# A change to a kernel

A Trainium2 kernel in Tile for eight cores. Each change is traced through the code before it is run; then its result is given, and at the end why.

## The inputs

From the reference program:

~~~python
D_MODEL = 1024
BATCH = 1
SEQ = 4096
DEPTH = 1
CHUNK = 64
N_LEFT_CHUNKS = 8
BAND = (N_LEFT_CHUNKS + 1) * CHUNK
MIX_WIDTH = D_MODEL
ATTN_WIDTH = MIX_WIDTH // 2
HEAD_DIM = 64
N_HEADS = ATTN_WIDTH // HEAD_DIM
REL_CLIP = 256
POOL_WIDTH = MIX_WIDTH - ATTN_WIDTH
POOL_WINDOWS = (2, 4, 8, 16)
N_POOL_GROUPS = len(POOL_WINDOWS)
POOL_GROUP = POOL_WIDTH // N_POOL_GROUPS
IN_WIDTH = 3 * ATTN_WIDTH + POOL_WIDTH + MIX_WIDTH
EPS = 1e-6
NEG_INF = -1e30
kernel_name = "hybrid_chunk_attn_pool_block"
_drawn_inputs = setup_float32
def setup_float32(seed: int = 0) -> dict:
    key = jax.random.key(0)
    ks = jax.random.split(key, 12)
    f32 = jnp.float32
    x = jax.random.normal(ks[0], (BATCH, SEQ, D_MODEL), f32)
    c = jax.random.normal(ks[1], (BATCH, D_MODEL), f32)
    norm_g = 1.0 + 0.02 * jax.random.normal(ks[2], (DEPTH, D_MODEL), f32)
    w_ada = 0.5 * D_MODEL ** -0.5 * jax.random.normal(ks[3], (DEPTH, D_MODEL, 3 * D_MODEL), f32)
    b_ada = 0.02 * jax.random.normal(ks[4], (DEPTH, 3 * D_MODEL), f32)
    w_in = D_MODEL ** -0.5 * jax.random.normal(ks[5], (DEPTH, D_MODEL, IN_WIDTH), f32)
    q_norm_g = 1.0 + 0.02 * jax.random.normal(ks[6], (DEPTH, HEAD_DIM), f32)
    k_norm_g = 1.0 + 0.02 * jax.random.normal(ks[7], (DEPTH, HEAD_DIM), f32)
    rel_bias = 0.5 * jax.random.normal(ks[8], (DEPTH, N_HEADS, 2 * REL_CLIP + 1), f32)
    w_pool = POOL_GROUP ** -0.5 * jax.random.normal(ks[9], (DEPTH, N_POOL_GROUPS, POOL_GROUP, POOL_GROUP), f32)
    pool_scale = 1.0 + 0.02 * jax.random.normal(ks[10], (DEPTH, POOL_WIDTH), f32)
    w_out = MIX_WIDTH ** -0.5 * jax.random.normal(ks[11], (DEPTH, MIX_WIDTH, D_MODEL), f32)
    return {"x": x, "c": c, "norm_g": norm_g, "w_ada": w_ada, "b_ada": b_ada,
            "w_in": w_in, "q_norm_g": q_norm_g, "k_norm_g": k_norm_g,
            "rel_bias": rel_bias, "w_pool": w_pool, "pool_scale": pool_scale,
            "w_out": w_out}
def setup_float32(seed=0):
    import zlib
    import numpy as np
    out = dict(_drawn_inputs(seed))
    spreads = {}
    factors = {'norm_g': 7.117,
     'b_ada': 3.612,
     'q_norm_g': 8.0,
     'k_norm_g': 8.0,
     'rel_bias': 6.399,
     'pool_scale': 8.0}
    for name, (base, spread) in spreads.items():
        noise = np.random.default_rng([zlib.crc32(name.encode()), seed]).standard_normal(out[name].shape)
        drawn = base * np.exp(spread * noise) if base else spread * noise
        out[name] = __import__('jax').numpy.asarray(drawn.astype(out[name].dtype))
    for name, factor in factors.items():
        out[name] = (out[name] * factor).astype(out[name].dtype)
    return out
def setup_inputs():
    return {k: jnp.asarray(v).astype(jnp.bfloat16) for k, v in setup_float32(0).items()}
~~~

## The kernel

This version passes the check below.

~~~python
import ml_dtypes
import numpy as np
import concourse.bass as bass
from concourse import mybir
from concourse.libnrt import (
    PhysicalAddress,
    get_dma_mask_from_physical,
    logical_to_physical_core_id,
)
from concourse.masks import make_identity
BF = mybir.dt.bfloat16
F32 = mybir.dt.float32
ACT = mybir.ActivationFunctionType
ALU = mybir.AluOpType
AX = mybir.AxisListType
POOL = mybir.EngineType.Pool
SP = mybir.EngineType.SP
N_ARMS = 512
WINDOWS = (2, 4, 8, 16)
EPS = 1e-6
MASKED = -1e30
def input_shard_spec():
    every = ("core_a", "core_b", "hbm")
    return {
        "x": (None, every, None),
        "w_ada": (None, None, every),
        "b_ada": (None, every),
    }
def _band_tables():
    s = np.arange(128)[:, None]
    t = np.arange(128)[None, :]
    t16 = np.arange(16)[None, :]
    body = np.zeros((128, 4, 128), np.float32)
    first = np.zeros((128, 4, 128), np.float32)
    prev = np.zeros((128, 4, 16), np.float32)
    for g, w in enumerate(WINDOWS):
        inside = (s <= t) & (s > t - w)
        body[:, g] = inside / w - (s == t)
        first[:, g] = inside / np.minimum(t + 1, w) - (s == t)
        prev[:, g] = ((s - 128) > (t16 - w)) / w
    flat = lambda a: a.reshape(128, -1)
    ordinary = np.concatenate([flat(body), flat(prev), np.zeros((128, 2))], axis=1)
    rank0 = np.concatenate(
        [flat(first), flat(prev) * 0, np.full((128, 2), MASKED)], axis=1
    )
    per_rank = np.stack([rank0] + [ordinary] * 7)
    return per_rank.astype(ml_dtypes.bfloat16), ordinary.astype(ml_dtypes.bfloat16)
def _targets(arm):
    rank = arm.logical % 8
    base = arm.logical - rank
    phys = [
        logical_to_physical_core_id(base + r, arm.node_id_4 & 1, trn_type="TRN2")
        for r in range(8)
    ]
    return rank, phys
def _engines(phys, src, dst):
    return get_dma_mask_from_physical(phys[src], phys[dst])
def kernel(tc, ins, outs):
    nc = tc.nc
    out = outs[0]
    x, w_in, w_out = ins["x"], ins["w_in"], ins["w_out"]
    per_rank_np, ordinary_np = _band_tables()
    per_rank_tab = nc.inline_tensor(per_rank_np, name="band_first")
    ordinary_tab = nc.inline_tensor(ordinary_np, name="band_rest")
    gate_dram = nc.dram_tensor("gate_row", [8, 128], F32)
    ext_dram = nc.dram_tensor("bias_ext", [8, 768], BF)
    recv = [nc.dram_tensor(f"recv{i}", [8, 128, 1024], BF) for i in range(4)]
    arm_phys = [logical_to_physical_core_id(r, 0, trn_type="TRN2") for r in range(8)]
    into0 = sum(bin(_engines(arm_phys, r, 0)).count("1") for r in range(1, 8))
    from contextlib import ExitStack
    with ExitStack() as es:
        cst = es.enter_context(tc.tile_pool(name="cst", bufs=1))
        big = es.enter_context(tc.tile_pool(name="big", bufs=1))
        wk = es.enter_context(tc.tile_pool(name="wk", bufs=2))
        sm = es.enter_context(tc.tile_pool(name="sm", bufs=4))
        att = es.enter_context(tc.tile_pool(name="att", bufs=3))
        ps = es.enter_context(tc.psum_pool(name="ps", bufs=1))
        def bank(b, shape=(128, 512), dt=F32):
            return ps.tile(list(shape), dt, name=f"bank{b}", offset=2048 * b)
        TR, PV = 4, 5
        fil_turn = [0]
        def filt():
            fil_turn[0] ^= 1
            return bank(6 + fil_turn[0])
        ident = cst.tile([128, 128], BF, name="ident")
        ident_f = cst.tile([24, 24], F32, name="ident_f")
        flip = cst.tile([128, 128], BF, name="flip")
        warm = cst.tile([128, 512], BF, name="warm")
        c_rows = cst.tile([8, 128], BF, name="c_rows")
        g_rows = cst.tile([8, 128], BF, name="g_rows")
        stage = cst.tile([8, 128], BF, name="stage")
        cz = cst.tile([128, 8, 9], BF, name="cz")
        gcol = cst.tile([128, 8], F32, name="gcol")
        flag = cst.tile([128, 1], F32, name="flag")
        cols = cst.tile([128, 8], F32, name="cols")
        wada = cst.tile([128, 8, 384], BF, name="wada")
        bada = cst.tile([3, 128], BF, name="bada")
        modrow = cst.tile([3, 128], F32, name="modrow")
        every = cst.tile([24, 128], F32, name="every")
        eps_t = cst.tile([128, 1], F32, name="eps_t")
        modc = cst.tile([128, 16], F32, name="modc")
        G = cst.tile([128, 8], F32, name="G")
        qg = cst.tile([128, 1], F32, name="qg")
        gate_b = cst.tile([128, 1024], F32, name="gate_b")
        bandF = cst.tile([128, 578], BF, name="bandF")
        bandR = cst.tile([128, 578], BF, name="bandR")
        ext = cst.tile([8, 768], BF, name="ext")
        rb = cst.tile([8, 513], BF, name="rb")
        wpool = cst.tile([128, 4, 128], BF, name="wpool")
        xt = big.tile([128, 4, 1024], BF, name="xt")
        hT = big.tile([128, 8, 512], BF, name="hT")
        win = big.tile([128, 8, 3072], BF, name="win")
        wout = big.tile([128, 8, 1024], BF, name="wout")
        kvo = big.tile([128, 2, 4, 512], BF, name="kvo")
        kvh = big.tile([128, 2, 4, 512], BF, name="kvh")
        qz = big.tile([128, 4, 2, 512], BF, name="qz")
        szT = big.tile([128, 8, 512], BF, name="szT")
        u = big.tile([128, 4, 512], BF, name="u")
        uh = big.tile([128, 512], BF, name="uh")
        yT = big.tile([128, 8, 512], BF, name="yT")
        bias = big.tile([128, 8, 640], BF, name="bias")
        kTo, vo = kvo[:, 0], kvo[:, 1]
        kTh, vh = kvh[:, 0], kvh[:, 1]
        es.enter_context(tc.manual_schedule())
        nc.scalar.dma_start(out=c_rows[:], in_=ins["c"][0].rearrange("(a p) -> a p", p=128))
        nc.scalar.dma_start(out=bada[:], in_=ins["b_ada"][0].rearrange("(a p) -> a p", p=128))
        nc.scalar.dma_start(out=g_rows[:], in_=ins["norm_g"][0].rearrange("(a p) -> a p", p=128))
        nc.scalar.dma_start(out=rb[:], in_=ins["rel_bias"][0])
        for half in range(2):
            nc.sync.dma_start(out=wada[:, half * 4:half * 4 + 4, :], in_=ins["w_ada"][0, half * 512:half * 512 + 512].rearrange("(k p) c -> p k c", p=128))
        for i in range(4):
            nc.sync.dma_start(out=xt[:, i, :], in_=x[0, i * 128:(i + 1) * 128, :])
        def load_win(c0, k, n, w=512):
            nc.sync.dma_start(
                out=win[:, k:k + n, c0:c0 + w],
                in_=w_in[0, k * 128:(k + n) * 128, c0:c0 + w].rearrange("(k p) c -> p k c", p=128),
            )
        load_win(512, 0, 2)
        nc.vector.memset(warm[:], 0.0)
        nc.vector.memset(eps_t[:], EPS)
        nc.vector.memset(cz[:], 0.0)
        nc.vector.memset(uh[:], 0.0)
        warm_act = sm.tile([128, 1], F32, name="ss")
        nc.scalar.activation(out=warm_act[:], in_=eps_t[:], func=ACT.Sqrt)
        make_identity(nc, ident[:])
        nc.gpsimd.memset(ident_f[:], 0.0)
        make_identity(nc, ident_f[:], nomemset=True)
        shared = [every[:], kvh[:], uh[:]] + [r[:, :, :] for r in recv]
        cc = es.enter_context(
            tc.collective(replica_groups=[list(range(8))], shared_outs=shared, sems=10)
        )
        s_mod, s_kv, s_u = cc.sems[0], cc.sems[1], cc.sems[2]
        s_out = cc.sems[3:10]
        nc.gpsimd.memset(qz[64:128, :, 0, :], 0.0)
        nc.gpsimd.memset(qz[0:64, :, 1, :], 0.0)
        def spin(n):
            w = bank(7)
            for _ in range(n):
                nc.tensor.matmul(w[:], lhsT=warm[:, 0:128], rhs=warm[:], start=True, stop=True)
        spin(6)
        pc = bank(4, (128, 1024), BF)
        nc.tensor.transpose(pc[:, 0:8], c_rows[:], ident[0:8, 0:8])
        for j in range(3):
            nc.vector.tensor_copy(out=cz[:, :, 4 * j], in_=pc[:, 0:8])
        spin(2)
        pm = bank(5)
        for k in range(8):
            for j in range(3):
                nc.tensor.matmul(pm[0:3, 0:128], lhsT=cz[:, k, 3 * j:3 * j + 3], rhs=wada[:, k, j * 128:(j + 1) * 128], start=k == 0 and j == 0, stop=k == 7 and j == 2)
        def rms_stats(i, eng):
            ss = sm.tile([128, 1], F32, name="ss2")
            junk = wk.tile([128, 1024], BF, name="junk", tag="jk")
            if eng == "act":
                nc.scalar.activation(out=junk[:], in_=xt[:, i, :], func=ACT.Square, accum_out=ss[:])
            else:
                nc.vector.tensor_tensor_reduce(out=junk[:], in0=xt[:, i, :], in1=xt[:, i, :], scale=1.0, scalar=0.0, op0=ALU.mult, op1=ALU.add, accum_out=ss[:])
            return ss
        def rms_root(ss):
            sd = sm.tile([128, 1], F32, name="sd")
            nc.scalar.activation(out=sd[:], in_=ss[:], func=ACT.Sqrt, scale=1.0 / 1024, bias=eps_t[:])
            return sd
        def rms_apply(i, sd):
            rs = sm.tile([128, 1], F32, name="rs")
            nc.vector.reciprocal(out=rs[:], in_=sd[:])
            xi = wk.tile([128, 1024], BF, name="xn", tag="xo", bufs=4)
            nc.vector.tensor_scalar(out=xi[:], in0=xt[:, i, :], scalar1=rs[:], scalar2=None, op0=ALU.mult)
            return xi
        xT = [bank(b, (128, 2, 512), BF) for b in range(4)]
        def rms_turn(i, xi):
            for k in range(8):
                nc.tensor.transpose(xT[k // 2][:, k % 2, i * 128:(i + 1) * 128], xi[:, k * 128:(k + 1) * 128], ident[:])
        sd0 = rms_root(rms_stats(0, "act"))
        nc.vector.tensor_tensor(out=modrow[:], in0=pm[0:3, 0:128], in1=bada[:], op=ALU.add)
        nc.vector.memset(win[0:1, 2, 512:513], 0.0)
        inc = cc.remote_dma_broadcast_einops(every[:], modrow[:], remote_sem=s_mod, repeat="R p f -> S (R p) f")
        load_win(512, 2, 2)
        load_win(512, 4, 2)
        load_win(512, 6, 2)
        pg = bank(4, (128, 1024), BF)
        nc.tensor.transpose(pg[:, 0:8], g_rows[:], ident[0:8, 0:8])
        ss1 = rms_stats(1, "dve")
        ss2 = rms_stats(2, "act")
        sd1 = rms_root(ss1)
        sd2 = rms_root(ss2)
        spin(2)
        rms_turn(0, rms_apply(0, sd0))
        rms_turn(1, rms_apply(1, sd1))
        nc.vector.tensor_copy(out=gcol[:], in_=pg[:, 0:8])
        sd3 = rms_root(rms_stats(3, "act"))
        rms_turn(2, rms_apply(2, sd2))
        xi = rms_apply(3, sd3)
        cc.wait_inc(s_mod, inc, acquire=[every[:]])
        pmc = bank(5)
        nc.tensor.transpose(pmc[:, 0:24], every[:], ident_f[:])
        nc.vector.scalar_tensor_tensor(out=G[:], in0=pmc[:, 8:16], scalar=1.0, in1=gcol[:], op0=ALU.add, op1=ALU.mult)
        nc.vector.tensor_copy(out=modc[:], in_=pmc[:, 0:16])
        rms_turn(3, xi)
        for k in range(8):
            src = xT[k // 2][:, k % 2, :]
            if k in (2, 3, 6, 7):
                nc.scalar.activation(out=hT[:, k, :], in_=src, func=ACT.Identity, scale=G[:, k:k + 1], bias=modc[:, k:k + 1])
            else:
                nc.vector.tensor_scalar(out=hT[:, k, :], in0=src, scalar1=G[:, k:k + 1], scalar2=modc[:, k:k + 1], op0=ALU.mult, op1=ALU.add)
        nc.sync.dma_start(out=gate_dram[:, :], in_=every[16:24, :])
        for k in range(0, 8, 4):
            load_win(1024, k, 4)
        nc.sync.dma_start(out=stage[0:4, :], in_=ins["pool_scale"][0].rearrange("(a p) -> a p", p=128))
        for row, name in ((4, "q_norm_g"), (5, "k_norm_g")):
            for half in range(2):
                nc.sync.dma_start(out=stage[row:row + 1, half * 64:(half + 1) * 64], in_=ins[name][:, :])
        nc.gpsimd.memset(flip[:], 0.0)
        nc.gpsimd.affine_select(out=flip[:], in_=flip[:], compare_op=ALU.not_equal, fill=1.0, base=-127, pattern=[[1, 128]], channel_multiplier=1)
        nc.gpsimd.tensor_copy(out=ext[:, 0:383], in_=rb[:, 0:1].to_broadcast([8, 383]))
        nc.gpsimd.tensor_copy(out=ext[:, 383:767], in_=rb[:, 0:384])
        nc.gpsimd.memset(ext[:, 767:768], 0.0)
        nc.sync.dma_start(out=ext_dram[:, :], in_=ext[:])
        for k in range(0, 8, 4):
            load_win(0, k, 4)
        pid = nc.sync.partition_id()
        nc.sync.dma_start(out=bandF[:], in_=per_rank_tab[bass.ds(pid, 1), :, :].rearrange("a p c -> (a p) c"))
        nc.sync.dma_start(out=bias[:], in_=bass.AP(ext_dram, 0, [[1, 128], [768, 8], [1, 640]]))
        for k in range(0, 8, 4):
            load_win(1536, k, 4)
        nc.sync.dma_start(out=gate_b[:], in_=bass.AP(gate_dram, 0, [[0, 128], [1, 1024]]))
        for k in range(0, 8, 4):
            load_win(2048, k, 4)
        def rows_to_cols(b, n, reverse, ms=range(4)):
            if not reverse:
                tp = bank(b, (128, 1024), BF)
                for m in ms:
                    nc.tensor.transpose(tp[:, m * 128:(m + 1) * 128], n[:, m * 128:(m + 1) * 128], ident[:])
                return tp
            tp = bank(b)
            for m in ms:
                nc.tensor.matmul(tp[:, m * 128:(m + 1) * 128], lhsT=n[:, m * 128:(m + 1) * 128], rhs=flip[:], start=True, stop=True)
            return tp
        def proj_rows(ps, i, c0, ks=range(8)):
            for k in ks:
                nc.tensor.matmul(ps, lhsT=hT[:, k, i * 128:(i + 1) * 128], rhs=win[:, k, c0:c0 + 512], start=k == 0, stop=k == 7)
        def norm_square(ps):
            sq = wk.tile([128, 512], F32, name="sq", tag="jk")
            nc.scalar.activation(out=sq[:], in_=ps, func=ACT.Square)
            return sq
        def norm_stats(sq):
            ss = sm.tile([128, 8], F32, name="hss")
            nc.vector.tensor_reduce(out=ss[:], in_=sq[:].rearrange("p (h d) -> p h d", d=64), axis=AX.X, op=ALU.add)
            sd = sm.tile([128, 8], F32, name="hsd")
            nc.scalar.activation(out=sd[:], in_=ss[:], func=ACT.Sqrt, scale=1.0 / 64, bias=eps_t[:])
            return sd
        def norm_apply(ps, sd):
            rs = sm.tile([128, 8], F32, name="hrs")
            nc.vector.reciprocal(out=rs[:], in_=sd[:])
            n = wk.tile([128, 512], BF, name="hn")
            nc.vector.tensor_tensor(
                out=n[:].rearrange("p (h d) -> p h d", d=64),
                in0=ps.rearrange("p (h d) -> p h d", d=64),
                in1=rs[:].unsqueeze(2).to_broadcast([128, 8, 64]),
                op=ALU.mult,
            )
            return n
        kp = [bank(4 + i) for i in range(4)]
        for k in range(8):
            for i in range(4):
                nc.tensor.matmul(kp[i][:], lhsT=hT[:, k, i * 128:(i + 1) * 128], rhs=win[:, k, 512:1024], start=k == 0, stop=k == 7)
        def k_out(i, n):
            tp = rows_to_cols(4 + i, n, False)
            nc.vector.tensor_copy(out=kTo[:, :, i * 128:(i + 1) * 128], in_=tp[:, 0:512].rearrange("p (m t) -> p m t", m=4))
        def do_v(i):
            vp = bank(i)
            proj_rows(vp[:], i, 1024)
            nc.scalar.copy(out=vo[:, i, :], in_=vp[:])
        sd0 = norm_stats(norm_square(kp[0][:]))
        sq1 = norm_square(kp[1][:])
        do_sq2 = lambda: norm_square(kp[2][:])
        sd1 = norm_stats(sq1)
        n0 = norm_apply(kp[0][:], sd0)
        sd2 = norm_stats(do_sq2())
        n1 = norm_apply(kp[1][:], sd1)
        sd3 = norm_stats(norm_square(kp[3][:]))
        do_v(0)
        do_v(1)
        n2 = norm_apply(kp[2][:], sd2)
        k_out(0, n0)
        n3 = norm_apply(kp[3][:], sd3)
        do_v(2)
        k_out(1, n1)
        do_v(3)
        k_out(2, n2)
        k_out(3, n3)
        nc.vector.memset(wout[0:1, 0, 0:1], 0.0)
        def send_next(srcs, dst, sem):
            for arm in tc.SwitchCoreId([POOL], n=N_ARMS):
                rank, phys = _targets(arm)
                to, frm = (rank + 1) % 8, (rank - 1) % 8
                pa = PhysicalAddress.from_phys(phys[to])
                cc.remote_dma_fused([bass.RemoteDMATransfer(
                    dma_engine_mask=_engines(phys, rank, to), srcs=[srcs],
                    dsts=[bass.Dst(dst, rid=arm.pa.rid, pnc=pa.pnc, write_sem=sem.sem)])])
                cc.wait_inc(sem, bin(_engines(phys, frm, rank)).count("1"), acquire=[dst])
        nc.gpsimd.tensor_copy(out=flag[:], in_=bandF[:, 576:577])
        nc.gpsimd.memset(bias[64:128, :, 576:640], MASKED)
        nc.gpsimd.memset(bias[0:64, :, 0:64], MASKED)
        nc.gpsimd.tensor_scalar(out=bias[:, :, 0:128], in0=bias[:, :, 0:128], scalar1=flag[:], scalar2=None, op0=ALU.add)
        nc.gpsimd.tensor_scalar(out=gate_b[:], in0=gate_b[:], scalar1=0.5, scalar2=None, op0=ALU.mult)
        send_next(kvo[:], kvh[:], s_kv)
        nc.sync.dma_start(out=wout[:], in_=w_out[0].rearrange("(k p) c -> p k c", p=128))
        for k in range(0, 8, 4):
            load_win(2560, k, 4)
        nc.sync.dma_start(out=bandR[:], in_=ordinary_tab[:, :])
        nc.sync.dma_start(out=wpool[:], in_=ins["w_pool"][0].rearrange("g i o -> i g o"))
        pcol = bank(3, (128, 1024), BF)
        nc.tensor.transpose(pcol[:, 0:6], stage[0:6, :], ident[0:6, 0:6])
        nc.vector.tensor_copy(out=cols[:, 0:6], in_=pcol[:, 0:6])
        nc.vector.scalar_tensor_tensor(out=qg[:], in0=cols[:, 4:5], scalar=0.125, in1=cols[:, 5:6], op0=ALU.mult, op1=ALU.mult)
        def q_out(i, n):
            tp = rows_to_cols(7 - i, n, True)
            for hh in range(2):
                ps64 = slice(hh * 64, (hh + 1) * 64)
                dst = qz[ps64, :, hh, i * 128:(i + 1) * 128]
                src = tp[ps64, 0:512].rearrange("p (m t) -> p m t", m=4)
                if hh == 0:
                    nc.vector.tensor_scalar(out=dst, in0=src, scalar1=qg[ps64, :], scalar2=None, op0=ALU.mult)
                else:
                    nc.scalar.activation(out=dst, in_=src, func=ACT.Copy, scale=qg[ps64, :])
        qp = {i: bank(7 - i) for i in (3, 2, 1, 0)}
        qs = lambda i: norm_stats(norm_square(qp[i][:]))
        proj_rows(qp[3][:], 3, 0)
        sd3 = qs(3)
        proj_rows(qp[2][:], 2, 0)
        n3 = norm_apply(qp[3][:], sd3)
        sd2 = qs(2)
        q_out(3, n3)
        proj_rows(qp[1][:], 1, 0)
        n2 = norm_apply(qp[2][:], sd2)
        sd1 = qs(1)
        q_out(2, n2)
        proj_rows(qp[0][:], 0, 0)
        n1 = norm_apply(qp[1][:], sd1)
        sd0 = qs(0)
        order = [(i, h) for i in (3, 2, 1, 0) for h in range(8)]
        negm, rsum, pvs, pts, ps_ = {}, {}, {}, {}, {}
        def scores(n):
            i, h = order[n]
            m, hh = divmod(h, 2)
            sps = bank(2 * (n % 2), (128, 1024))
            tok = slice(i * 128, (i + 1) * 128)
            if h == 0:
                negm[i] = sm.tile([128, 8], F32, name="negm")
                rsum[i] = sm.tile([128, 8], F32, name="rsum")
            nh = (4 - i) * 128
            nc.tensor.matmul(sps[:, 512 - nh:512], lhsT=qz[:, m, hh, tok], rhs=kTh[:, m, i * 128:512], start=True, stop=True)
            nc.tensor.matmul(sps[:, 512:512 + (i + 1) * 128], lhsT=qz[:, m, hh, tok], rhs=kTo[:, m, 0:(i + 1) * 128], start=True, stop=True)
            sp = att.tile([128, 640], F32, name="sp")
            nc.vector.tensor_tensor_reduce(
                out=sp[:], in0=sps[:, i * 128:i * 128 + 640], in1=bias[:, h, :], scale=-1.0, scalar=3.0e38,
                op0=ALU.add, op1=ALU.min, accum_out=negm[i][:, h:h + 1])
            if i > 0:
                t = 4 - i
                blk = bias[:, h, t * 128:(t + 1) * 128]
                nc.gpsimd.tensor_scalar(out=blk, in0=blk, scalar1=flag[:], scalar2=None, op0=ALU.add)
            p = att.tile([128, 640], BF, name="p")
            nc.scalar.activation(out=p[:], in_=sp[:], func=ACT.Exp, scale=-1.0, bias=negm[i][:, h:h + 1], accum_out=rsum[i][:, h:h + 1])
            ps_[n] = p
        def turn(n):
            p = ps_.pop(n)
            tp = bank(TR, (128, 1024), BF)
            for t in range(5):
                nc.tensor.transpose(tp[:, t * 128:(t + 1) * 128], p[:, t * 128:(t + 1) * 128], ident[:])
            pt = att.tile([128, 640], BF, name="pt")
            if n % 2 == 1:
                nc.scalar.copy(out=pt[:], in_=tp[:, 0:640])
            else:
                nc.vector.tensor_copy(out=pt[:], in_=tp[:, 0:640])
            pts[n] = pt
        def values(n):
            i, h = order[n]
            if h == 0:
                pvs[i] = bank(PV)
            pt = pts.pop(n)
            for t in range(5):
                w = i + t
                v = vh[:, w, h * 64:(h + 1) * 64] if w < 4 else vo[:, w - 4, h * 64:(h + 1) * 64]
                nc.tensor.matmul(pvs[i][:, h * 64:(h + 1) * 64], lhsT=pt[:, t * 128:(t + 1) * 128], rhs=v, start=t == 0, stop=t == 4)
        a_tiles = {}
        def normalise(i, h0, h1):
            if h0 == 0:
                a_tiles[i] = wk.tile([128, 512], BF, name="a")
            rinv = sm.tile([128, 8], F32, name="rinv")
            nc.vector.reciprocal(out=rinv[:, h0:h1], in_=rsum[i][:, h0:h1])
            nc.vector.tensor_tensor(
                out=a_tiles[i][:, h0 * 64:h1 * 64].rearrange("p (h d) -> p h d", d=64),
                in0=pvs[i][:, h0 * 64:h1 * 64].rearrange("p (h d) -> p h d", d=64),
                in1=rinv[:, h0:h1].unsqueeze(2).to_broadcast([128, h1 - h0, 64]), op=ALU.mult)
        def gated(i, m0, m1):
            tok = slice(i * 128, (i + 1) * 128)
            tp = rows_to_cols(TR, a_tiles[i], True, range(m0, m1))
            nc.vector.tensor_tensor(
                out=yT[:, m0:m1, tok], in0=tp[:, m0 * 128:m1 * 128].rearrange("p (m t) -> p m t", t=128),
                in1=szT[:, m0:m1, tok], op=ALU.mult)
        later = []
        def flush():
            while later:
                later.pop(0)()
        def fill_u(i):
            ps_u = filt()
            for k in range(0, 8, 2):
                proj_rows(ps_u[:], i, 1536, range(k, k + 2))
                if k == 6:
                    nc.scalar.copy(out=u[:, i, :], in_=ps_u[:])
                yield 2
        def fill_z(g):
            zp = filt()
            c0 = 2048 + g * 128
            for k in range(8):
                nc.tensor.matmul(zp[:], lhsT=win[:, k, c0:c0 + 128], rhs=hT[:, k, :], start=k == 0, stop=k == 7)
                if k == 7:
                    t = wk.tile([128, 512], F32, name="t", tag="jk")
                    nc.scalar.activation(out=t[:], in_=zp[:], func=ACT.Tanh, scale=0.5)
                    later.append(lambda: nc.vector.scalar_tensor_tensor(out=szT[:, g, :], in0=t[:], scalar=1.0, in1=zp[:], op0=ALU.add, op1=ALU.mult))
                if k % 2:
                    yield 2
        mixes = {}
        def fill_mix(g):
            mp = filt()
            ch = slice(g * 128, (g + 1) * 128)
            for i in (3, 2, 1, 0):
                band = bandF if i == 0 else bandR
                before = uh[:, ch] if i == 0 else u[:, i - 1, ch]
                nc.tensor.matmul(mp[:, i * 128:(i + 1) * 128], lhsT=u[:, i, ch], rhs=band[:, g * 128:(g + 1) * 128], start=True, stop=False)
                nc.tensor.matmul(mp[:, i * 128:i * 128 + 16], lhsT=before, rhs=band[:, 512 + g * 16:512 + (g + 1) * 16], start=False, stop=True)
            mixes[g] = wk.tile([128, 512], BF, name="mix")
            nc.scalar.copy(out=mixes[g][:], in_=mp[:])
            yield 1.2
        def fill_pool(g):
            flush()
            yp = filt()
            nc.tensor.matmul(yp[:], lhsT=wpool[:, g, :], rhs=mixes[g][:], start=True, stop=True)
            nc.vector.scalar_tensor_tensor(out=yT[:, 4 + g, :], in0=yp[:], scalar=cols[:, g:g + 1], in1=szT[:, 4 + g, :], op0=ALU.mult, op1=ALU.mult)
            yield 1
        def deliver(i, o, cs, sem):
            tok = slice(i * 128, (i + 1) * 128)
            for arm in tc.SwitchCoreId([POOL, SP], n=N_ARMS):
                rank, phys = _targets(arm)
                if rank == 0:
                    nc.gpsimd.dma_start(out=out[0, tok, cs], in_=o[:, cs])
                    cc.wait_inc(sem, into0, acquire=[recv[i][:, :, cs]])
                    nc.sync.dma_start(
                        out=out[0].rearrange("(r j p) d -> r j p d", r=8, j=4)[1:8, i, :, cs],
                        in_=recv[i][1:8, :, cs])
                else:
                    pa = PhysicalAddress.from_phys(phys[0])
                    cc.remote_dma(recv[i][rank][:, cs], o[:, cs], remote_sem=sem, pid=pa.pnc, routing_id=arm.pa.rid, dma_engine_mask=_engines(phys, rank, 0))
        def out_mm(po, i, half, ms, first, last):
            tok = slice(i * 128, (i + 1) * 128)
            for m in ms:
                nc.tensor.matmul(po[:], lhsT=yT[:, m, tok], rhs=wout[:, m, half * 512:(half + 1) * 512], start=first and m == ms[0], stop=last and m == ms[-1])
        def fill_out(i):
            o = wk.tile([128, 1024], BF, name="o", tag="xo", bufs=4)
            for half in range(2):
                cs = slice(half * 512, (half + 1) * 512)
                po = filt()
                out_mm(po, i, half, (4, 5), True, False)
                yield 2
                out_mm(po, i, half, (6, 7), False, False)
                yield 2
                out_mm(po, i, half, (0, 1), False, False)
                yield 2
                out_mm(po, i, half, (2, 3), False, True)
                def fin(po=po, cs=cs, half=half):
                    nc.vector.tensor_tensor(out=o[:, cs], in0=po[:], in1=xt[:, i, cs], op=ALU.add)
                    if half == 1:
                        deliver(i, o, slice(0, 1024), s_out[i])
                later.append(fin)
                yield 2
        last_po = []
        def fill_last():
            for half in range(2):
                last_po.append(filt())
                out_mm(last_po[half], 0, half, (4, 5, 6, 7), True, False)
                yield 4
        def chain(*gens):
            for g in gens:
                yield from g
        pace = {3: 5.3, 2: 5.3, 1: 5.2, 0: 4.0}
        fillers = chain(
            fill_u(2), fill_u(1), fill_u(0), *[fill_z(g) for g in range(5)], fill_mix(0),
            fill_z(5), fill_pool(0), fill_mix(1), fill_z(6), fill_pool(1), fill_mix(2),
            fill_z(7), fill_pool(2), fill_mix(3), fill_pool(3),
            fill_out(3), fill_out(2), fill_out(1), fill_last())
        scores(0)
        scores(1)
        u3 = bank(4)
        proj_rows(u3[:], 3, 1536)
        nc.scalar.copy(out=u[:, 3, :], in_=u3[:])
        send_next(u[112:128, 3, :], uh[112:128, :], s_u)
        q_out(1, n1)
        n0 = norm_apply(qp[0][:], sd0)
        q_out(0, n0)
        wout_jobs = [(m, half) for m in range(8) for half in range(2)]
        spent, budget = 0.0, 0.0
        for n, (i, h) in enumerate(order):
            turn(n)
            if n > 0 and h == 0:
                values(n - 1)
                normalise(i + 1, 0, 8)
            if n + 2 < 32:
                scores(n + 2)
            if h > 0:
                values(n - 1)
            flush()
            if h == (4 if i == 2 else 1) and i < 3:
                gated(i + 1, 0, 4)
            if n < 16:
                m, half = wout_jobs[n]
                w = wout[:, m, half * 512:(half + 1) * 512]
                nc.gpsimd.tensor_tensor(out=w, in0=w, in1=gate_b[:, half * 512:(half + 1) * 512], op=ALU.mult)
            if i == 0 and h == 5:
                normalise(0, 0, 4)
            if i == 0 and h == 6:
                gated(0, 0, 2)
            budget += pace[i]
            while spent < budget:
                spent += next(fillers, 99)
        for _ in fillers:
            pass
        flush()
        values(31)
        for half in range(2):
            out_mm(last_po[half], 0, half, (0, 1), False, False)
        normalise(0, 4, 8)
        gated(0, 2, 4)
        o = wk.tile([128, 1024], BF, name="o", tag="xo", bufs=4)
        for half in range(2):
            out_mm(last_po[half], 0, half, (2, 3), False, True)
            for b in range(2):
                cs = slice(half * 512 + b * 256, half * 512 + (b + 1) * 256)
                nc.vector.tensor_tensor(out=o[:, cs], in0=last_po[half][:, b * 256:(b + 1) * 256], in1=xt[:, 0, cs], op=ALU.add)
                deliver(0, o, cs, s_out[(0, 4, 5, 6)[2 * half + b]])
~~~

## The check

Each version is built for the chip and then run in the instruction-level simulator with its race detector on. The run must end, and the outputs must be finite and agree with the reference within bounds. A version can fail by a data race, a semaphore race, a deadlock, NaN or inf, wrong values, a read of memory that it has not written, or a refusal by the build. The simulator fills memory that was never written with NaN and refuses most reads of bytes that still belong to an earlier tile. Tile gives a tile its slot at its first write; tiles of one tag take their slots in the order in which the code first writes them, while other ready work may be reordered; a deadlock over slots is found when the kernel is built.

## Change 1, to the kernel above

~~~diff
--- before.py
+++ after.py
@@ -64,7 +64,7 @@
     ordinary_tab = nc.inline_tensor(ordinary_np, name="band_rest")
     gate_dram = nc.dram_tensor("gate_row", [8, 128], F32)
     ext_dram = nc.dram_tensor("bias_ext", [8, 768], BF)
-    recv = [nc.dram_tensor(f"recv{i}", [8, 128, 1024], BF) for i in range(4)]
+    recv = {i: nc.dram_tensor(f"recv{i}", [8, 128, 1024], BF) for i in (2, 3)}
     arm_phys = [logical_to_physical_core_id(r, 0, trn_type="TRN2") for r in range(8)]
     into0 = sum(bin(_engines(arm_phys, r, 0)).count("1") for r in range(1, 8))
     from contextlib import ExitStack
@@ -77,11 +77,13 @@
         ps = es.enter_context(tc.psum_pool(name="ps", bufs=1))
         def bank(b, shape=(128, 512), dt=F32):
             return ps.tile(list(shape), dt, name=f"bank{b}", offset=2048 * b)
-        TR, PV = 4, 5
-        fil_turn = [0]
-        def filt():
-            fil_turn[0] ^= 1
-            return bank(6 + fil_turn[0])
+        PV = 5
+        fil_banks = [4, 6, 7]
+        def filt(keep=False):
+            b = fil_banks.pop(0)
+            if not keep:
+                fil_banks.append(b)
+            return bank(b)
         ident = cst.tile([128, 128], BF, name="ident")
         ident_f = cst.tile([24, 24], F32, name="ident_f")
         flip = cst.tile([128, 128], BF, name="flip")
@@ -93,7 +95,7 @@
         gcol = cst.tile([128, 8], F32, name="gcol")
         flag = cst.tile([128, 1], F32, name="flag")
         cols = cst.tile([128, 8], F32, name="cols")
-        wada = cst.tile([128, 8, 384], BF, name="wada")
+        wada = cst.tile([128, 8, 384], BF, name="wada", tag="wg")
         bada = cst.tile([3, 128], BF, name="bada")
         modrow = cst.tile([3, 128], F32, name="modrow")
         every = cst.tile([24, 128], F32, name="every")
@@ -101,7 +103,6 @@
         modc = cst.tile([128, 16], F32, name="modc")
         G = cst.tile([128, 8], F32, name="G")
         qg = cst.tile([128, 1], F32, name="qg")
-        gate_b = cst.tile([128, 1024], F32, name="gate_b")
         bandF = cst.tile([128, 578], BF, name="bandF")
         bandR = cst.tile([128, 578], BF, name="bandR")
         ext = cst.tile([8, 768], BF, name="ext")
@@ -110,6 +111,7 @@
         xt = big.tile([128, 4, 1024], BF, name="xt")
         hT = big.tile([128, 8, 512], BF, name="hT")
         win = big.tile([128, 8, 3072], BF, name="win")
+        recv_sb = {i: big.tile([128, 7, 1024], BF, name=f"recv_sb{i}") for i in (0, 1)}
         wout = big.tile([128, 8, 1024], BF, name="wout")
         kvo = big.tile([128, 2, 4, 512], BF, name="kvo")
         kvh = big.tile([128, 2, 4, 512], BF, name="kvh")
@@ -145,12 +147,14 @@
         make_identity(nc, ident[:])
         nc.gpsimd.memset(ident_f[:], 0.0)
         make_identity(nc, ident_f[:], nomemset=True)
-        shared = [every[:], kvh[:], uh[:]] + [r[:, :, :] for r in recv]
+        shared = [every[:], kvh[:], uh[:]] + [recv[i][:, :, :] for i in (2, 3)] + [recv_sb[i][:] for i in (0, 1)]
         cc = es.enter_context(
             tc.collective(replica_groups=[list(range(8))], shared_outs=shared, sems=10)
         )
         s_mod, s_kv, s_u = cc.sems[0], cc.sems[1], cc.sems[2]
         s_out = cc.sems[3:10]
+        nc.gpsimd.memset(flip[:], 0.0)
+        nc.gpsimd.affine_select(out=flip[:], in_=flip[:], compare_op=ALU.not_equal, fill=1.0, base=-127, pattern=[[1, 128]], channel_multiplier=1)
         nc.gpsimd.memset(qz[64:128, :, 0, :], 0.0)
         nc.gpsimd.memset(qz[0:64, :, 1, :], 0.0)
         def spin(n):
@@ -182,7 +186,7 @@
         def rms_apply(i, sd):
             rs = sm.tile([128, 1], F32, name="rs")
             nc.vector.reciprocal(out=rs[:], in_=sd[:])
-            xi = wk.tile([128, 1024], BF, name="xn", tag="xo", bufs=4)
+            xi = wk.tile([128, 1024], BF, name="xn", tag="xo", bufs=3)
             nc.vector.tensor_scalar(out=xi[:], in0=xt[:, i, :], scalar1=rs[:], scalar2=None, op0=ALU.mult)
             return xi
         xT = [bank(b, (128, 2, 512), BF) for b in range(4)]
@@ -228,8 +232,6 @@
         for row, name in ((4, "q_norm_g"), (5, "k_norm_g")):
             for half in range(2):
                 nc.sync.dma_start(out=stage[row:row + 1, half * 64:(half + 1) * 64], in_=ins[name][:, :])
-        nc.gpsimd.memset(flip[:], 0.0)
-        nc.gpsimd.affine_select(out=flip[:], in_=flip[:], compare_op=ALU.not_equal, fill=1.0, base=-127, pattern=[[1, 128]], channel_multiplier=1)
         nc.gpsimd.tensor_copy(out=ext[:, 0:383], in_=rb[:, 0:1].to_broadcast([8, 383]))
         nc.gpsimd.tensor_copy(out=ext[:, 383:767], in_=rb[:, 0:384])
         nc.gpsimd.memset(ext[:, 767:768], 0.0)
@@ -241,16 +243,15 @@
         nc.sync.dma_start(out=bias[:], in_=bass.AP(ext_dram, 0, [[1, 128], [768, 8], [1, 640]]))
         for k in range(0, 8, 4):
             load_win(1536, k, 4)
+        gate_b = cst.tile([128, 1536], F32, name="gate_b", tag="wg")[:, 0:1024]
         nc.sync.dma_start(out=gate_b[:], in_=bass.AP(gate_dram, 0, [[0, 128], [1, 1024]]))
         for k in range(0, 8, 4):
             load_win(2048, k, 4)
-        def rows_to_cols(b, n, reverse, ms=range(4)):
+        def rows_to_cols(tp, n, reverse, ms=range(4)):
             if not reverse:
-                tp = bank(b, (128, 1024), BF)
                 for m in ms:
                     nc.tensor.transpose(tp[:, m * 128:(m + 1) * 128], n[:, m * 128:(m + 1) * 128], ident[:])
                 return tp
-            tp = bank(b)
             for m in ms:
                 nc.tensor.matmul(tp[:, m * 128:(m + 1) * 128], lhsT=n[:, m * 128:(m + 1) * 128], rhs=flip[:], start=True, stop=True)
             return tp
@@ -283,7 +284,7 @@
             for i in range(4):
                 nc.tensor.matmul(kp[i][:], lhsT=hT[:, k, i * 128:(i + 1) * 128], rhs=win[:, k, 512:1024], start=k == 0, stop=k == 7)
         def k_out(i, n):
-            tp = rows_to_cols(4 + i, n, False)
+            tp = rows_to_cols(bank(4 + i, (128, 1024), BF), n, False)
             nc.vector.tensor_copy(out=kTo[:, :, i * 128:(i + 1) * 128], in_=tp[:, 0:512].rearrange("p (m t) -> p m t", m=4))
         def do_v(i):
             vp = bank(i)
@@ -333,7 +334,7 @@
         nc.vector.tensor_copy(out=cols[:, 0:6], in_=pcol[:, 0:6])
         nc.vector.scalar_tensor_tensor(out=qg[:], in0=cols[:, 4:5], scalar=0.125, in1=cols[:, 5:6], op0=ALU.mult, op1=ALU.mult)
         def q_out(i, n):
-            tp = rows_to_cols(7 - i, n, True)
+            tp = rows_to_cols(bank(7 - i), n, True)
             for hh in range(2):
                 ps64 = slice(hh * 64, (hh + 1) * 64)
                 dst = qz[ps64, :, hh, i * 128:(i + 1) * 128]
@@ -370,7 +371,7 @@
             nh = (4 - i) * 128
             nc.tensor.matmul(sps[:, 512 - nh:512], lhsT=qz[:, m, hh, tok], rhs=kTh[:, m, i * 128:512], start=True, stop=True)
             nc.tensor.matmul(sps[:, 512:512 + (i + 1) * 128], lhsT=qz[:, m, hh, tok], rhs=kTo[:, m, 0:(i + 1) * 128], start=True, stop=True)
-            sp = att.tile([128, 640], F32, name="sp")
+            sp = att.tile([128, 640], F32, name="sp", bufs=2)
             nc.vector.tensor_tensor_reduce(
                 out=sp[:], in0=sps[:, i * 128:i * 128 + 640], in1=bias[:, h, :], scale=-1.0, scalar=3.0e38,
                 op0=ALU.add, op1=ALU.min, accum_out=negm[i][:, h:h + 1])
@@ -383,10 +384,10 @@
             ps_[n] = p
         def turn(n):
             p = ps_.pop(n)
-            tp = bank(TR, (128, 1024), BF)
+            tp = bank(2 * (n % 2), (128, 1024), BF)
             for t in range(5):
                 nc.tensor.transpose(tp[:, t * 128:(t + 1) * 128], p[:, t * 128:(t + 1) * 128], ident[:])
-            pt = att.tile([128, 640], BF, name="pt")
+            pt = att.tile([128, 640], BF, name="pt", bufs=2)
             if n % 2 == 1:
                 nc.scalar.copy(out=pt[:], in_=tp[:, 0:640])
             else:
@@ -413,7 +414,7 @@
                 in1=rinv[:, h0:h1].unsqueeze(2).to_broadcast([128, h1 - h0, 64]), op=ALU.mult)
         def gated(i, m0, m1):
             tok = slice(i * 128, (i + 1) * 128)
-            tp = rows_to_cols(TR, a_tiles[i], True, range(m0, m1))
+            tp = rows_to_cols(filt(), a_tiles[i], True, range(m0, m1))
             nc.vector.tensor_tensor(
                 out=yT[:, m0:m1, tok], in0=tp[:, m0 * 128:m1 * 128].rearrange("p (m t) -> p m t", t=128),
                 in1=szT[:, m0:m1, tok], op=ALU.mult)
@@ -463,19 +464,22 @@
                 rank, phys = _targets(arm)
                 if rank == 0:
                     nc.gpsimd.dma_start(out=out[0, tok, cs], in_=o[:, cs])
-                    cc.wait_inc(sem, into0, acquire=[recv[i][:, :, cs]])
-                    nc.sync.dma_start(
-                        out=out[0].rearrange("(r j p) d -> r j p d", r=8, j=4)[1:8, i, :, cs],
-                        in_=recv[i][1:8, :, cs])
+                    landed = recv[i][1:8, :, cs] if i in recv else recv_sb[i][:, :, cs]
+                    cc.wait_inc(sem, into0, acquire=[landed])
+                    dst = out[0].rearrange("(r j p) d -> j r p d", r=8, j=4)[i, 1:8, :, cs]
+                    if i not in recv:
+                        dst = dst.rearrange("r p d -> p r d")
+                    nc.sync.dma_start(out=dst, in_=landed)
                 else:
                     pa = PhysicalAddress.from_phys(phys[0])
-                    cc.remote_dma(recv[i][rank][:, cs], o[:, cs], remote_sem=sem, pid=pa.pnc, routing_id=arm.pa.rid, dma_engine_mask=_engines(phys, rank, 0))
+                    there = recv[i][rank][:, cs] if i in recv else recv_sb[i][:, rank - 1, cs]
+                    cc.remote_dma(there, o[:, cs], remote_sem=sem, pid=pa.pnc, routing_id=arm.pa.rid, dma_engine_mask=_engines(phys, rank, 0))
         def out_mm(po, i, half, ms, first, last):
             tok = slice(i * 128, (i + 1) * 128)
             for m in ms:
                 nc.tensor.matmul(po[:], lhsT=yT[:, m, tok], rhs=wout[:, m, half * 512:(half + 1) * 512], start=first and m == ms[0], stop=last and m == ms[-1])
         def fill_out(i):
-            o = wk.tile([128, 1024], BF, name="o", tag="xo", bufs=4)
+            o = wk.tile([128, 1024], BF, name="o", tag="xo", bufs=3)
             for half in range(2):
                 cs = slice(half * 512, (half + 1) * 512)
                 po = filt()
@@ -495,18 +499,17 @@
         last_po = []
         def fill_last():
             for half in range(2):
-                last_po.append(filt())
+                last_po.append(filt(keep=True))
                 out_mm(last_po[half], 0, half, (4, 5, 6, 7), True, False)
                 yield 4
         def chain(*gens):
             for g in gens:
                 yield from g
-        pace = {3: 5.3, 2: 5.3, 1: 5.2, 0: 4.0}
+        pace = {3: 5.0, 2: 5.0, 1: 5.0, 0: 3.2}
         fillers = chain(
-            fill_u(2), fill_u(1), fill_u(0), *[fill_z(g) for g in range(5)], fill_mix(0),
+            fill_u(1), fill_u(0), *[fill_z(g) for g in range(5)], fill_mix(0),
             fill_z(5), fill_pool(0), fill_mix(1), fill_z(6), fill_pool(1), fill_mix(2),
-            fill_z(7), fill_pool(2), fill_mix(3), fill_pool(3),
-            fill_out(3), fill_out(2), fill_out(1), fill_last())
+            fill_z(7), fill_pool(2), fill_mix(3), fill_pool(3), fill_out(3), fill_out(2), fill_out(1), fill_last())
         scores(0)
         scores(1)
         u3 = bank(4)
@@ -515,18 +518,17 @@
         send_next(u[112:128, 3, :], uh[112:128, :], s_u)
         q_out(1, n1)
         n0 = norm_apply(qp[0][:], sd0)
+        for _ in fill_u(2):
+            pass
         q_out(0, n0)
         wout_jobs = [(m, half) for m in range(8) for half in range(2)]
         spent, budget = 0.0, 0.0
         for n, (i, h) in enumerate(order):
             turn(n)
+            if n > 0:
+                values(n - 1)
             if n > 0 and h == 0:
-                values(n - 1)
                 normalise(i + 1, 0, 8)
-            if n + 2 < 32:
-                scores(n + 2)
-            if h > 0:
-                values(n - 1)
             flush()
             if h == (4 if i == 2 else 1) and i < 3:
                 gated(i + 1, 0, 4)
@@ -539,8 +541,14 @@
             if i == 0 and h == 6:
                 gated(0, 0, 2)
             budget += pace[i]
+            placed = n + 2 >= 32
             while spent < budget:
+                if not placed and spent >= budget - 2.1:
+                    scores(n + 2)
+                    placed = True
                 spent += next(fillers, 99)
+            if not placed:
+                scores(n + 2)
         for _ in fillers:
             pass
         flush()
@@ -549,7 +557,7 @@
             out_mm(last_po[half], 0, half, (0, 1), False, False)
         normalise(0, 4, 8)
         gated(0, 2, 4)
-        o = wk.tile([128, 1024], BF, name="o", tag="xo", bufs=4)
+        o = wk.tile([128, 1024], BF, name="o", tag="xo", bufs=3)
         for half in range(2):
             out_mm(last_po[half], 0, half, (2, 3), False, True)
             for b in range(2):
~~~

### Trace

1. Hunks in order.
 - `recv` becomes a dict of DRAM buffers for i = 2, 3.
 - Bank 4 leaves `TR` and joins `fil_banks = [4, 6, 7]`; `filt(keep=True)` removes a bank.
 - `wada` takes tag "wg"; the old `gate_b` goes.
 - `recv_sb` adds two SBUF tiles [128, 7, 1024] BF, and `shared` lists them.
 - The `flip` writes move earlier on GpSimd.
 - Tag "xo" goes from 4 to 3 slots.
 - `gate_b` becomes the first 1024 columns of a second "wg" tile.
 - `rows_to_cols` takes a tile; `k_out` and `q_out` pass banks 4+i and 7-i.
 - `sp` and `pt` drop to 2 slots; `turn` moves to bank 2*(n%2); `gated` uses `filt()`.
 - `deliver` chooses DRAM or SBUF landing; `fill_last` keeps its banks; paces change.
 - `fill_u(2)` runs before the loop; `values` moves ahead; `scores(n + 2)` moves among the fillers.

2. Does SBUF hold it? Bytes per partition, rounded to 32.
 - cst: 256+96+256+1024 = 1632; three 256 rows 2400; cz 160 → 2560; gcol, flag, cols 2656; wg 6144 → 8800; bada 9056; modrow and every 10080; eps 10112; modc 10176; G and qg 10240; two bands of 1184 → 12608; ext 14144; rb 1056 → 15200; wpool 16224.
 - big: xt and hT 16384; win 49152 → 65536; recv_sb 28672 → 94208; wout 110592; kvo, kvh, qz, szT 143360; u and uh 148480; yT 156672; bias 166912.
 - wk: jk 4096, xo 6144, hn, a, mix 6144 = 16384. sm: ten tags of four 32-byte slots = 1280. att: 5120+3840+2560 = 11520.
 - Total 212320. The Trainium skill's SBUF page gives 224 KiB less 16 KiB of descriptor scratch, about 212,800. It fits by about 500 bytes.

3. Can `gate_b` overwrite live `wada`? Tag "wg" has one slot of 6144 bytes for both shapes (8*384*2 and 1536*4). The last `wada` reader is the `pm` matmul loop, issued long before the `gate_b` DMA. That loop depends on nothing behind the DMA, so the slot wait ends. Columns 0:1024 are all written by the DMA before the 0.5 scaling; columns above are never read.

4. Does `turn` in bank 0 or 2 destroy scores? n=0: `scores(0)` uses banks 0–1, the DVE reduce reads them into sp, Exp makes p, and `turn(0)` transposes p into bank 0. The PE needs p, which needs the reduce, so the old data is finished. `scores(2)` is issued later in iteration 0 and waits for the pt copy. n=1 does this in banks 2–3. n=29 issues `scores(31)` on banks 2–3 after `turn(29)`. n=30 and 31 set `placed` true at once. Each `scores(n + 2)` is placed once: inside the loop, or by `if not placed`.

5. Two slots for sp and pt? sp(n+2) takes sp(n)'s slot; its Exp was issued with `scores(n)`. `turn(n)` writes pt(n) while pt(n-1) awaits `values(n-1)`, and `turn(n+1)` comes after that read. Two live tiles suffice. At h=0, `values(n-1)` precedes `normalise(i + 1, 0, 8)`, and the new bank 5 tile is first written in the next iteration. Both hold.

6. Can the filler rotation reuse an unfinished bank? The early `fill_u(2)` takes bank 4 after the `u3` copy, leaving [6, 7, 4]. `fill_u(1)` takes 6 after `q_out(1)`, `fill_u(0)` takes 7 after `q_out(0)`.
 A z filler reads its bank last through `later`. z4 ends at spent 56, mix0 at 57.2 uses the next bank, z5 a third. z5 needs 8 units, so an iteration's `flush()` comes in between, and `fill_pool` flushes before its own `filt()`. A `gated` call adds one rotation, after a flush; at most one unfinished filler plus that call is live, against three banks.

7. Do the outputs arrive before use? Totals: u 16, z 64, mix 4.8, pool 4, out 48, last 8 = 144.8. Budget: 24*5 + 8*3.2 = 145.6, so the loop exhausts the fillers.
 `fill_out(3)` starts at 88.8, n=17; `gated(3, ...)` is at n=12 and the sixteen wout jobs end at n=15. `fill_out(2)` starts at 104.8, n=20 or later; its `gated` is n=17.
 `fill_out(1)` is the tight one. It starts at 120.8; n=24 has budget 123.2 and issues rows (4,5) and (6,7), reaching 124.8. Rows (0,1) come at n=25, after `gated(1, 0, 4)` there. yT is written first.

8. Do kept banks collide? `fill_out(1)` ends at 136.8 in n=28 (budget 136.0). n=29 flushes its last fin, then the first half of `fill_last` removes one bank, C. At n=30 `gated(0, 0, 2)` takes A and rotates it; the second half removes B. The final `gated(0, 2, 4)` gets A again, whose DVE read is ordered. B and C stay in `last_po` throughout.

9. Are the SBUF landings indexed consistently? Rank r writes `recv_sb[i][:, r-1, cs]`, r = 1..7, slots 0..6. Core 0 reads [128, 7, w] against `dst` rearranged to [128, 7, w] from output ranks 1:8. Dim 0 is the partition. Nothing else occupies these tiles, and `wait_inc(sem, into0, acquire=[landed])` precedes the sync read. Tile 0's four column slices use four distinct semaphores. The count depends on the engine masks, not on the destination memory.

10. Does xo with three slots overwrite a tile being sent? Order: xn0, xn1, xn2, xn3, o3, o2, o1, o0. Slots 0, 1, 2, 0, 1, 2, 0, 1. xn3 reuses xn0 after `rms_turn(0)`, issued earlier. o0 reuses o3, whose last reader is the `remote_dma` in `deliver(3)`, or the output DMA on core 0. Slot release depends on all accessors, and the send names `o[:, cs]` as its source, so the first o0 add waits for it. How the send's local completion is signalled is not printed; that is residual risk. The wait cannot close a cycle, since that send does not depend on o0.

11. Does moving `flip` matter? Memset and affine_select stay adjacent on GpSimd and the first reader is `q_out`. It is written earlier than before. `k_out` and `q_out` create the same banks with the same dtypes as their transposes and matmuls need.

12. Weighing. The space sum closes at 212320 of about 212,800, bank rotation and filler counts close with real values. The riskiest new access is the o0 write into o3's slot, closed by the tile release that depends on the `remote_dma` reading `o[:, cs]`. The forecast is a pass.

Verdict before the run: it passes the check (chance of passing: 73 in 100).

### Result

The version passed the check.

## Why change 1 passed

A near version deadlocked:

~~~text
concourse.bass_interp.DeadlockException: Deadlock detected!
Tile bank7_5581 (needed by I-5582, InstMatmult from kernel.py::254) is waiting for a slot of tag 'offset=14336 bytes=2048 bufs=1 align_bytes=32' of pool 'ps' (bufs=1); all of that tag's slots are held by bank7_5522.
If the tiles on a line above must be live at the same time, raise bufs= for their tag or give some of them another tag.
If tiles on the same bytes must be live at the same time, give one of them other bytes, for example with offset= or a larger ring window.
Core 0, ins I-5583, InstMatmult from kernel.py::254 deadlocked waiting for instruction I-5582, InstMatmult from kernel.py::254 to start in instruction I-5583
[cut]
~~~

From that version to this one:

~~~diff
--- before.py
+++ after.py
@@ -79,8 +79,10 @@
             return ps.tile(list(shape), dt, name=f"bank{b}", offset=2048 * b)
         PV = 5
-        fil_turn = [0]
-        def filt(shape=(128, 512), dt=F32):
-            fil_turn[0] += 1
-            return bank((4, 6, 7)[fil_turn[0] % 3], shape, dt)
+        fil_banks = [4, 6, 7]
+        def filt(keep=False):
+            b = fil_banks.pop(0)
+            if not keep:
+                fil_banks.append(b)
+            return bank(b)
         ident = cst.tile([128, 128], BF, name="ident")
         ident_f = cst.tile([24, 24], F32, name="ident_f")
@@ -498,5 +500,5 @@
         def fill_last():
             for half in range(2):
-                last_po.append(filt())
+                last_po.append(filt(keep=True))
                 out_mm(last_po[half], 0, half, (4, 5, 6, 7), True, False)
                 yield 4
~~~

The place that could break most easily is the tail. `fill_last` opens two accumulators that stay live until the adds that follow the closing `out_mm(last_po[half], 0, half, (2, 3), False, True)`. That matmul needs `yT` from `gated(0, 2, 4)`, which calls `filt()` itself. `last_po.append(filt(keep=True))` pops each accumulator's bank and never puts it back, so only one of the three banks still rotates.

The paces give this order of `filt()` calls: half 0 at n=29, `gated(0, 0, 2)` at n=30, half 1 at n=30, then `gated(0, 2, 4)`. These are calls 29 to 32. Here they get banks 6, 7, 4, 7. The last reuses the bank of `gated(0, 0, 2)`, whose DVE read waits on nothing later.

The near version cycles `(4, 6, 7)[fil_turn[0] % 3]`. Calls 29 and 32 both give index 2, bank 7. So `gated(0, 2, 4)` waits for half 0's bank, while half 0 cannot finish until that same `gated` has written `yT`. The message agrees: bank7_5581 waits for bank7_5522 with bufs=1; it names no variable, but by the diffs' line numbers its line 254 is the `flip` matmul of `rows_to_cols` (line 256 in this version), and of the callers of that matmul only `gated(0, 2, 4)` asks for bank 7 while a tile there, `last_po[0]`, is still open. The rule, that a one-slot tag must be free before the next tile's first write, comes from the message.

On a chip. No chip run of this version is shown, and a pass in the simulator leaves that open.

The trace in hindsight. The forecast was right. Step 8 decided it: half 0 keeps C, half 1 keeps B, and both `gated` calls share A. Recounting gives C = 6, A = 7, B = 4. The other counts agree: 212320 bytes with about 500 spare, fillers 144.8 against a budget of 145.6, and o0 reusing o3's slot. No count is false here, but step 6's bound of one unfinished filler beside a `gated` call leaves out the tail: at `gated(0, 2, 4)` two accumulators are open, as step 8 says.

Step 12 ranked the o0 write as riskiest, whereas the near run shows the kept banks were the sharper place. Step 10 rested on the unprinted completion signal of the send; the pass settles that doubt for the simulator and detector only. The pass also shows that the tiles fit and that this filler order does not deadlock in this build.

To carry over. When rotating PSUM banks also serve accumulators that stay open across later requests, number the requests through the tail and check that none lands on an open bank whose closing matmul depends on that request.
